# A change to a kernel

A Trainium2 kernel in raw Bass. Each change is traced through the code before it is run; then its result is given, and at the end why.

## The inputs

From the reference program:

~~~python
D_MODEL = 1024
BATCH = 1
SEQ = 256
DEPTH = 1
HG_HEADS = 8
HG_DK = 128
HG_DV = D_MODEL // HG_HEADS
HG_CHUNK = 32
NSA_HEADS = 8
NSA_GROUPS = 2
NSA_REP = NSA_HEADS // NSA_GROUPS
NSA_DK = 128
NSA_DV = 128
CMP_BLOCK = 32
CMP_STRIDE = 16
CMP_HIDDEN = 128
SLC_BLOCK = 64
SLC_TOPK = 16
WINDOW = 512
Q_BLOCK = 64
FORCE_SCORE = 1e4
REL_BUCKETS = 32
REL_MAX_DIST = 128
N_GROUPS = 4
EXP_PER_GROUP = 8
N_EXPERTS = N_GROUPS * EXP_PER_GROUP
TOPK_IN_GROUP = 2
D_EXPERT = D_MODEL // 2
MOE_BLOCK = 128
ALPHA = (2 * DEPTH) ** 0.25
BETA = (8 * DEPTH) ** -0.25
SPLITS = (HG_HEADS * HG_DK, HG_HEADS * HG_DK, HG_HEADS * HG_DV, HG_HEADS * HG_DV,
          NSA_HEADS * NSA_DK,
          NSA_GROUPS * NSA_DK, NSA_GROUPS * NSA_DV,
          NSA_GROUPS * NSA_DK, NSA_GROUPS * NSA_DV,
          NSA_GROUPS * NSA_DK, NSA_GROUPS * NSA_DV,
          3 * NSA_HEADS, D_MODEL, D_MODEL)
D_IN = sum(SPLITS)
N_MEM = 256
HEAD_DIM = 64
ATT_HEADS = 4
CONV_WIDTH = 384
def setup_inputs(seed=0):
    out = dict(first_inputs(seed))
    for name, value in second_inputs(seed + 1).items():
        if name != "x":
            out[name + "_2"] = value
    return out
def setup_inputs(seed=0):
    import zlib
    import numpy as np
    out = dict(_drawn_inputs(seed))
    spreads = {}
    factors = {'b_in': 4.49,
     'hg_lb_logits': 2.859,
     'hg_norm_w': 3.356,
     'cmp_pos_k': 8.0,
     'cmp_w1_k': 3.097,
     'cmp_b1_k': 64.0,
     'cmp_pos_v': 7.038,
     'cmp_b1_v': 8.0,
     'router_grp_b': 8.0,
     'router_exp_b': 3.375,
     'norm_mem_g_2': 8.0,
     'conv_b_2': 25.287,
     'conv_ln_b_2': 51.697,
     'k_k_2': 43.848,
     'lnx_g_2': 13.402,
     'lnx_b_2': 64.0,
     'conv_ln_g_2': 8.0,
     'k_a_2': 2.706,
     'norm_ffn_g_2': 6.839,
     'r_k_2': 2.795}
    for name, (base, spread) in spreads.items():
        noise = np.random.default_rng([zlib.crc32(name.encode()), seed]).standard_normal(out[name].shape)
        drawn = base * np.exp(spread * noise) if base else spread * noise
        out[name] = __import__('jax').numpy.asarray(drawn.astype(out[name].dtype))
    for name, factor in factors.items():
        out[name] = (out[name] * factor).astype(out[name].dtype)
    return out
~~~

## The kernel

This version passes the check below. Parts that the changes do not touch are left out, as marked.

~~~python
from contextlib import ExitStack
import numpy as np
import concourse.bass as bass
from concourse import mybir
F32 = mybir.dt.float32
ALU = mybir.AluOpType
ACT = mybir.ActivationFunctionType
AX = mybir.AxisListType
P = 128
D = 1024
KC = D // P
T = 256
# ... lines 13 to 65 left out
def scan_masks():
# ... lines 67 to 71 left out
    for d, late in enumerate((i < j, i > j)):
# ... lines 73 to 82 left out
VA = dict(b=0, mg=52, l0=68, l1=76, hgn=84, nmix=92, nmem=100, nffn=108)
VB = dict(mu0=0, mu1=12, w0=24, a0=30, kk=36, ka=39, rk=42, lxg=45, lxb=48, cb=51, cg=54, cbb=57, b1k=60, b1v=61)
# ... lines 85 to 99 left out
PLAN2 = [("h3T", 4), ("in2", 6), ("in2b", 2), ("w0", 2), ("w1", 2), ("gg", 2), ("a0", 2), ("a1", 2),
         ("kks", 1), ("vt", 2), ("ca", 1), ("kkb", 2), ("bon", 2), ("qa", 1), ("matt", 14),
         ("y2", 4), ("gnv", 2), ("gnb", 2), ("h4T", 8), ("scoreT", 1), ("aff", 1), ("affT", 1), ("rankT", 1)]
def build(nc, A, out):
    with ExitStack() as ctx:
# ... lines 105 to 107 left out
        def S(name):
            if name not in sems:
                sems[name] = ctx.enter_context(nc.semaphore(name))
            return sems[name]
# ... lines 112 to 160 left out
        def kxn(src, c0, n=512):
# ... lines 162 to 166 left out
        for i in (0, 2):
            w.append(("ada", kxn(A["ada_w"], 512 * i), (8, 512), None))
        for i in range(2):
            w.append(("q", kxn(wi, 512 * i), (8, 512), None))
        for i in (1, 3):
            w.append(("ada", kxn(A["ada_w"], 512 * i), (8, 512), None))
        late_ada = 4
        for name, c0, n, biased in (("f", 1024, 2, 0), ("v", 2048, 2, 1), ("g", 3072, 2, 1),
                                    ("nq", 4096, 2, 0), ("kvc", 5120, 1, 0), ("kvs", 5632, 1, 1),
                                    ("kvw", 6144, 1, 1)):
            for i in range(n):
                c = c0 + 512 * i
                w.append((name, kxn(wi, c), (8, 512), bi[:, c:c + 512] if biased else None))
                if n == 2:
                    w.append(("ada", kxn(A["ada_w"], 512 * late_ada), (8, 512), None))
                    late_ada += 1
        w.append(("gate", kxn(wi, 6656, 24), (8, 24), bi[:, 6656:6680]))
        for s in "kv":
            w.append(("cw1", A[f"cmp_w1_{s}"].rearrange("(i d) h -> d i h", d=P), (32, 128), None))
        w.append(("cw2", None, (2, 128), None))
        for i, c0 in enumerate((6680, 7192, 7704, 8216)):
            w.append(("mg", kxn(wi, c0), (8, 512), None))
        for s in ("w_br_hg", "w_br_nsa"):
            for i in range(2):
                w.append(("br", kxn(A[s], 512 * i), (8, 512), None))
        for c in range(2):
            w.append(("wout", kxn(A["w_out"], 512 * c), (8, 512), None))
        w.append(("router", None, (8, 36), None))
        w.append(("mem", None, (16, 256), None))
# ... lines 196 to 198 left out
        for i in IN2:
            w.append(("in2", kxn(A["w_in_2"], 512 * i), (8, 512), None))
        w.append(("up2", None, (3, 384), None))
        for i in range(2):
            w.append(("wout2", kxn(A["w_out_2"], 512 * i), (8, 512), None))
        w.append(("router2", pxk(A["w_router_2"]), (8, 16), None))
# ... lines 205 to 230 left out
        ada_tiles = [n for n, t in enumerate(w) if t[0] == "ada"]
# ... lines 232 to 236 left out
        biased = [i for i, t in enumerate(w) if t[3] is not None]
# ... lines 238 to 294 left out
        rstd = st[:, 140:142]
# ... lines 296 to 315 left out
        for h in range(HEADS):
            if h + 1 < HEADS:
                hg += [("update", h + 1, r) for r in range(2)]
            if h % 2 == 0:
                hg.append(("gate", h // 2, 0))
            hg.append(("out", h, 0))
# ... lines 322 to 328 left out
        for h in range(HEADS):
# ... lines 330 to 334 left out
            if 0 < h < HEADS - 2:
                nsa.append(("gate", h + 2, 0))
            nsa.append(("out", h, 2))
# ... lines 338 to 393 left out
        SG = [c3(3840), ring[:, wide + 1242:wide + 2010].rearrange("p (a b) -> p a b", a=3)]
        AA = [c3(4608), PF[:, 9:12]]
        KKs = c3(17792)
        TMc = AR[:, 18560:18816]
        VTOK = v3(AR[:, 7680:8448], TT)
        late4, late5 = ((N2 - 1 + k) % RING * TILE for k in (2, 3))
        lags = ring[:, late4:late4 + 12 * 284].rearrange("p (g n) -> p g n", g=12)
        tapc = AR[:, 20352:20448]
        taps = [v3(a, n) for a, n in ((AR[:, 11904:13184], 40), (ring[:, wide - 1920:wide - 128], 56))]
        front = [AR[:, 8448:11136], ring[:, late5:late5 + 2688]]
        KKIN, PIN, KIN, PEND, KEND = ([v3(f[:, o:o + 384], 3) for f in front] for o in (0, 1152, 1536, 1920, 2304))
        RIN = [[v3(f[:, 384 + 384 * i:768 + 384 * i], 3) for i in range(2)] for f in front]
        BI, BP, CUM = PEND, KEND, PIN
        RHS = [v3(AR[:, 11136:11904], HEADS6), v3(ring[:, late5 + 2688:late5 + 3456], HEADS6)]
        PP = [v3(AR[:, o:o + 576], HEADS6) for o in (14208, 15552)]
        PTOK, PR_ = [a[:, :, 0:64] for a in PP], [a[:, :, 64:96] for a in PP]
        KTOK = [AR[:, 14784:15168], AR[:, 15168:15552]]
        WU = [v3(ring[:, late4 + 768 * d:late4 + 768 * d + 768], HEADS6) for d in range(2)]
        GB = [v3(ring[:, late4 + 1536 + 768 * d:late4 + 2304 + 768 * d], NC4) for d in range(2)]
        small = [ring[:, wide - 1920 + 192 * i:wide - 1728 + 192 * i] for i in range(11)]
        DG = [v3(ring[:, late4 + 3072:late4 + 3840], NC4), v3(ring[:, wide + 192:wide + 960], NC4)]
        ATM, BT, KR, X, XT = (small[2 * i:2 * i + 2] for i in range(5))
        OM = [small[10], ring[:, late5 + 3456:late5 + 3648]]
        PONE = [ring[:, late4 + 3840:late4 + 4032], ring[:, late5 + 3840:late5 + 4032]]
# ... lines 418 to 423 stand in the diff
            return s if d == 0 else NC4 - 1 - s
        def unit(h):
            return (h % 2) * 3 + h // 2
        def block32(ap, c, u):
            return ap[32 * c:32 * c + 32, 32 * u:32 * u + 32]
        def b4(ap):
            return ap.rearrange("p (b n) -> p b n", b=4)
        def b6(ap):
            return ap.rearrange("p (a n) -> p a n", a=HEADS6)
        def dbanks(d):
            return ps[:, 2048 * d:2048 * d + 2048].rearrange("p (b n) -> p b n", b=4)
        def dbank(d, b, o, n):
            return ps[:, 2048 * d + 512 * b + o:2048 * d + 512 * b + o + n]
        def msk(name, d=None, rows=P):
# ... lines 438 to 443 stand in the diff
        HT1 = arena(4)[:, 0:512]
        HT2, hid2 = vv[:, 0:512], vv[0:64, 512:1024]
        gateR2 = v4(cst[:, 128:384], TT, 4)
        YE, rows2 = hTs[:, 1024:1536], hTs[:, 1536:2048]
        onehot2 = v3(cst[:, 384:448], TT)
        fg = (low[:, 0:512], low[:, 512:1024])
        up_at = [ring[:, (N2 + m) % RING * TILE:(N2 + m) % RING * TILE + TILE] for m in range(3)]
        up_at += [AR[:, 8192:12288], AR[:, 4096:8192]]
        up_at += [ring[:, (N2 + m) % RING * TILE:(N2 + m) % RING * TILE + TILE] for m in range(3, 6)]
        up_slots = [v3(a, 4) for a in up_at]
        down_slots = [v3(AR[:, o:o + TILE], 4) for o in (12288, 16384)]
        third_slot = v3(low[:], 4)
        third_loaded, third_before = loaded[(N2 - 1) % RING], load_count(N2 - 1)
        up_loaded = [S(f"up{k}_loaded") for k in range(4)]
        down_loaded = [S(f"down{k}_loaded") for k in range(2)]
        aff, rank = v3(st[:, 72:104], TT), v3(st[:, 202:234], TT)
        amax, asum = st[:, 104:106], st[:, 106:108]
        work, sel = (hTs[0:NE2, 256 * i:256 * i + 256] for i in (2, 3))
        top8 = hTs[0:NE2, 1024:1032]
        mmax, msum = st[:, 166:174], st[:, 190:198]
        kark, c2rk = st[:, 174:177], st[:, 111:114]
        def mprob(h):
            return v3(AR[:, 14208 + 512 * h:14720 + 512 * h], TT)
        def mprobT(h):
# ... lines 468 to 474 left out
        def _(sp):
            sp.dma_start(x, A["x"].rearrange("(t p) d -> p t d", p=P)).then_inc(S("x_loaded"), 16)
            def plain_tile(n):
# ... lines 478 to 484 left out
                if name == "cw2":
                    for i, s in enumerate("kv"):
# ... lines 487 to 493 left out
                elif name == "up2":
                    for i, s in enumerate(("decay_up_2", "iclr_up_2", "gate_up_2")):
# ... lines 496 to 511 left out
            def given_back(at, i=None):
                e, kind = order[at]
# ... lines 514 to 517 left out
            order = [(0, 0), (0, 1)]
            for e in range(1, 12):
                order += [(e, 0), (e, 1), (e - 1, 2)]
            for at in range(23):
# ... lines 522 to 529 left out
                tile1(*order[at], at)
            with sp.Fori(0, NE1 // 4 - 2) as i:
                for at in range(23, 35):
                    given_back(at - RING, i)
                    e, kind = order[at]
                    tile1(i * 4 + e, kind, at)
            sp.wait_ge(S("up_full"), 4 * (NE1 - 1))
            tile1(NE1 - 1, 2, 3 * NE1 - 1)
            for n in range(R2, N2):
                plain_tile(n)
            def up_tile(e, m, k):
                src = pxk(A[("w_e_gate_2", "w_e_up_2")[m % 2]][e])[:, 4 * (m // 2):4 * (m // 2) + 4, :]
                sp.dma_start(up_slots[k], src).then_inc(up_loaded[k // 2], 16)
            def down_tile(e, m):
                src = pxk(A["w_e_down_2"][e][m * 512:(m + 1) * 512, :])
                sp.dma_start(down_slots[m], src).then_inc(down_loaded[m], 16)
            def third_tile(e):
                src = pxk(A["w_e_down_2"][e][0:512, :])
                sp.dma_start(third_slot, src).then_inc(third_loaded, 16)
            sp.wait_ge(S("cu_ready"), 1)
            for j, q in LAGS[0:10]:
                sp.dma_start(lags[32 * j:32 * j + 32, q::4, :], CU[32 * q:32 * q + 32, :, j:j + 284])\
                    .then_inc(S("lags_loaded"), 16)
            tile_read(sp, N2 - RING)
# ... lines 554 to 559 stand in the diff
                tile_read(sp, N2 + m - RING)
                up_tile(0, m, m)
            up_tile(0, 3, 3)
            down_tile(0, 0)
            sp.wait_ge(S("mix_ready"), 2)
            sp.wait_ge(S("strips_added"), 4)
            up_tile(1, 0, 4)
            for m in range(1, 4):
                tile_read(sp, N2 + 2 + m - RING)
                up_tile(1, m, 4 + m)
            is_full(sp, J("rankT"))
            third_tile(1)
            def ups(turn, e, half):
                for m in range(2 * half, 2 * half + 2):
                    sp.wait_ge(S("up2_tiles"), turn * 8 + (2 * e + half + 1 + UP0))
                    up_tile(turn * 4 + (e + 2), m, 4 * (e % 2) + m)
            def downs(turn, e):
                j = e % 4
                if j == 0:
                    sp.wait_ge(S("down2_tiles"), turn * 8 + (2 * e + 2))
                    down_tile(turn * 4 + (e + 1), 1)
                    down_tile(turn * 4 + (e + 2), 0)
                elif j == 1:
                    sp.wait_ge(S("down2_tiles"), turn * 8 + (2 * e + 2))
# ... lines 584 to 606 left out
        def _(pool):
# ... lines 608 to 616 left out
            asked = [0]
            def rsqrt(dst, src):
                asked[0] += 1
                pool.wait_ge(S("variance_ready"), asked[0])
                half = C("mhalf").to_broadcast([P, src.shape[1]])
                nc.gpsimd.tensor_tensor(dst, src, half, ALU.pow).then_inc(S("rstd_ready"), 1)
            def halves(order=(0, 1)):
                for t in order:
                    rsqrt(rstd[:, t:t + 1], rstd[:, t:t + 1])
# ... lines 626 to 634 left out
            for k, s in (("kk", "k_k_2"), ("ka", "k_a_2"), ("rk", "r_k_2"), ("lxg", "lnx_g_2"), ("lxb", "lnx_b_2"),
                         ("cb", "conv_b_2"), ("cg", "conv_ln_g_2"), ("cbb", "conv_ln_b_2"), ("b1k", "cmp_b1_k"),
                         ("b1v", "cmp_b1_v")):
                vectors.append((1, VB[k], rows(s)))
# ... lines 639 to 659 left out
            def bias_rows(dst, h0, count, name):
                for t in range(TT):
                    src = bass.AP(relrow.tensor, 255 - P * t + P * 2 * T * h0,
                                  [[2 * T - 1, P], [P * 2 * T, count], [1, T]])
# ... lines 664 to 696 left out
            for t in (0, 0, 1, 1):
                rsqrt(rstd[:, t:t + 1], rstd[:, t:t + 1])
# ... lines 699 to 745 left out
            for i, (o, n) in enumerate(((0, 40), (40, 56))):
# ... lines 747 to 766 left out
            for p, pair in enumerate(PAIRS):
                for lev, m in enumerate(MERGES):
                    for d, t in pair:
                        mask = mid(msk(f"mergeT{m}_", d), HEADS6)
                        if lev == 0:
                            pool.wait_ge(S("prod_out"), 8 * p + d + 1)
                            ptt(b6(XT[d]), b6(ATM[d]), mask, ALU.mult).then_inc(S("om_out"), 1)
                            pool.wait_ge(S("om_out"), 14 * p + 2 * d + 1)
                            ptt(b6(XT[d]), b6(XT[d]), mid(msk("eye32"), HEADS6), ALU.add)\
                                .then_inc(S("om_out"), 1)
                        else:
                            if lev >= 2:
                                pool.wait_ge(S("lev_full"), 16 * p + 4 * (lev - 2) + d + 1)
                            ptt(b6(OM[d]), b6(ATM[d]), mask, ALU.mult).then_inc(S("om_out"), 1)
                for d, t in pair:
                    pool.wait_ge(S("prep_ready"), 4 * p + 2 + d + 1)
                    if p:
                        pool.wait_ge(S("rg_out"), 4 * p - 2 + 2 * d)
                    ptt(DG[d].rearrange("p c (a n) -> p c a n", a=3),
                        msk("eye64").unsqueeze(1).unsqueeze(1).to_broadcast([P, NC4, 3, 64]),
                        last(decc[d].rearrange("p a c -> p c a"), 64), ALU.mult).then_inc(S("om_out"), 1)
                if not p:
                    pool.wait_ge(S("mixer_inputs"), 3)
                    ptt(CV, CV, mid(CS[:, 0, :], 3), ALU.mult).then_inc(S("mixer_inputs"), 1)
                for d in range(2):
# ... lines 792 to 800 stand in the diff
                pool.wait_ge(S("turned2"), count)
                for t in range(TT):
                    ins = nc.gpsimd.tensor_copy(gateR2[:, t], mid(gatep[:, t, cols], 4))
                ins.then_inc(S("gate_ready"), 1)
            with pool.Fori(0, (NE2 - 1) // 3) as i:
                for j in range(3):
                    pool.wait_ge(S("picked2"), i * 3 + (j + 1))
                    nc.gpsimd.tensor_copy(onehot2, onep[:, :, bass.ds(i * 96 + CAP * (j + 1), CAP)])\
                        .then_inc(S("onehot2_ready"), 1)
                    gate_columns(bass.ds(i * 96 + CAP * j, CAP), i * 3 + (j + 1))
            gate_columns(slice(CAP * (NE2 - 1), CAP * NE2), NE2)
            pool.wait_ge(S("down2_tiles"), 2 * (NE2 - 3) + 1)
            for half in range(2):
                load(fg[half], A["final_norm_g_2"][0, 512 * half:512 * half + 512].partition_broadcast(P), "fg_loaded")
            halves()
        @block.scalar
        def _(act):
            act_n = [0]
            def link(ins):
                act_n[0] += 1
                ins.then_inc(S("act_step"), 1)
                act.wait_ge(S("act_step"), act_n[0])
            def ident_bias(dst, src, bias):
                return nc.scalar.activation(dst, src, ACT.Identity, bias=bias)
# ... lines 825 to 829 left out
            for j in (0, 2):
                act.wait_ge(S("modc_ready"), j // 2 + 1)
                is_full(act, jH(j))
                for i in range(2):
                    k = 2 * j + i
                    ins = nc.scalar.activation(hT[:, k, :], v3(bank(jH(j)), 2)[:, i, :], ACT.Identity,
                                               bias=modc[:, k:k + 1], scale=modc[:, 8 + k:9 + k])
# ... lines 837 to 839 left out
            for i, r in enumerate(VROWS):
# ... lines 841 to 856 left out
            for i, c in enumerate(REL_PARTS):
# ... lines 858 to 875 left out
            nc.scalar.activation(E[:], B[:], ACT.Exp, scale=-1.0).then_inc(S("forget_out"), 1)
# ... lines 877 to 921 left out
            def heads_turned(j):
                is_full(act, jOHT(j))
                for i in range(2):
                    ins = nc.scalar.activation(OHT[:, 2 * j + i, :], v3(bank(jOHT(j)), 2)[:, i, :], ACT.Copy,
                                               scale=col(0, VA["hgn"] + 2 * j + i))
# ... lines 927 to 965 left out
            for j in range(4):
                is_full(act, J("memT", j))
                for i in range(2):
                    ins = nc.scalar.activation(memT[:, 2 * j + i, :], v3(bank(J("memT", j)), 2)[:, i, :], ACT.Copy,
                                               scale=col(0, VA["nmem"] + 2 * j + i))
                frees(ins, J("memT", j))
            act.wait_ge(S("modc_ready"), 3)
            for j in (0, 2):
                is_full(act, J("h2T", j))
                for i in range(2):
                    k = 2 * j + i
                    ins = nc.scalar.activation(hT[:, k, :], v3(bank(J("h2T", j)), 2)[:, i, :], ACT.Identity,
                                               bias=modc2[:, k:k + 1], scale=modc2[:, 8 + k:9 + k])
# ... lines 979 to 1046 left out
            link(nc.scalar.activation(arena(0)[:, 1024:2048], last_sums, ACT.Copy, accum_out=mv[:, 1, 0:1]))
            link(nc.scalar.activation(mv[:, 1, 1:2], mv[:, 1, 0:1], ACT.Copy, scale=-1.0 / 1024))
# ... lines 1049 to 1055 left out
            for j in (0, 2):
                is_full(act, J("h3T", j))
                for i in range(2):
                    ins = nc.scalar.activation(hT[:, 2 * j + i, :], v3(bank(J("h3T", j)), 2)[:, i, :], ACT.Copy,
                                               scale=col(0, VA["nmix"] + 2 * j + i))
# ... lines 1061 to 1085 left out
            def decays(p, d):
# ... lines 1087 to 1089 left out
                nc.scalar.activation(KKIN[d], BP[d], ACT.Exp, scale=-DECAY)
                nc.scalar.activation(RIN[d][p], BI[d], ACT.Exp, scale=-DECAY)
                nc.scalar.activation(KIN[d], BI[d], ACT.Exp, scale=DECAY)
                nc.scalar.activation(decc[d], decc[d], ACT.Exp, scale=-DECAY).then_inc(S("decay_exps"), 1)
# ... lines 1094 to 1114 left out
            def mexp(h):
                act.wait_ge(S("mem_scores"), h + 1)
                for t in range(TT):
                    ins = nc.scalar.activation(mprob(h)[:, t, :], v3(bank(jM(f"S{h}")), TT)[:, t, :], ACT.Exp,
                                               bias=mmax[:, 2 * h + t:2 * h + t + 1], scale=0.125,
# ... lines 1120 to 1138 left out
            frees(nc.scalar.activation(TMc, bank(jM("CM"), 256), ACT.Copy, scale=1.0 / 384), jM("CM"))
# ... lines 1140 to 1144 left out
            frees(nc.scalar.activation(CS[:, 0, :], bank(jM("CR"), 256), ACT.Sqrt, bias=C("eps_conv"),
                                       scale=1.0 / 384), jM("CR"))
            for p, pair in enumerate(PAIRS):
                for d, t in pair:
                    act.wait_ge(S("tok_full"), 6 * p + 3 * d + 1)
                    nc.scalar.copy(RHS[d][:, :, 0:64], v3(dbank(d, 2, 0, 384), 6)).then_inc(S("tok_out"), 1)
                    for i, (b, dst) in enumerate(((3, PTOK[d]), (0, b6(KTOK[d])))):
# ... lines 1152 to 1156 left out
                for lev in range(4):
                    for d, t in pair:
                        act.wait_ge(S("lev_full"), 16 * p + 4 * lev + 2 + d + 1)
                        nc.scalar.copy(X[d], dbank(d, 3, 192, 192)).then_inc(S("x_out"), 1)
                for d, t in pair:
                    for i in range(2):
                        act.wait_ge(S("rhs_full"), 6 * p + 2 + 2 * d + i + 1)
                        nc.scalar.activation(WU[d][:, 3 * i:3 * i + 3, :], v3(dbank(d, 1 + i, 0, 384), 3), ACT.Copy,
                                             scale=-1.0).then_inc(S("solve_out"), 1)
                if p + 1 < len(PAIRS):
                    act.wait_ge(S("mixer_inputs"), 4)
                    for c in range(3):
                        ins = nc.scalar.activation(MIX[:, 2 + c, :], CV[:, c, :], ACT.Silu, bias=col(1, VB["cbb"] + c),
                                                   scale=col(1, VB["cg"] + c))
                    ins.then_inc(S("mixer_acts"), 1)
                    for d, t in PAIRS[p + 1]:
                        decays(p + 1, d)
                else:
                    nc.scalar.activation(st[0:1, 236:237], ident[0:1, 0:1], ACT.Sqrt)
                for s in range(NC4):
                    n = NC4 * p + s
                    for d, t in pair:
                        if n == 2 * NC4 - 1:
                            continue
                        act.wait_ge(S("step_full"), 2 * n + d + 1)
                        nc.scalar.copy(HS[d][(n + 1) % 2], v3(dbank(d, chunk_at(d, s), 192, 192), 3))\
                            .then_inc(S("state_out"), 1)
                for d in range(2):
                    act.wait_ge(S("y_out"), 2 * p + d + 1)
                    if p:
                        act.wait_ge(S("strips_added"), d + 1)
                    nc.scalar.copy(b4(part[:, 512 * d:512 * d + 512]), dbanks(d)[:, :, 0:P])\
                        .then_inc(S("strips_out"), 1)
            for t in (1, 0):
                j = J("gnv", 1 - t)
# ... lines 1192 to 1197 stand in the diff
                frees(nc.scalar.activation(hT[:, k, :], bank(J("h4T", k), 256), ACT.Copy,
                                           scale=nffn8[:, k:k + 1]), J("h4T", k))
            nc.scalar.activation(st[0:1, 236:237], ident[0:1, 0:1], ACT.Exp)
            is_full(act, J("scoreT"))
            frees(nc.scalar.copy(scoreT, bank(J("scoreT"), T)), J("scoreT"))
            act.wait_ge(S("route_step"), 2)
            nc.scalar.activation(aff, aff, ACT.Exp).then_inc(S("route_exp"), 1)
            is_full(act, J("affT"))
            frees(nc.scalar.copy(work, bank(J("affT"), T, NE2)), J("affT"))
            act.wait_ge(S("router_bias_loaded"), 48)
            def gathered(turn, e):
                act.wait_ge(S("picked2"), turn * 4 + (e + 1))
                nc.scalar.copy(rows2, ps[:, 1536:2048]).then_inc(S("rows2_out"), 1)
            def units(turn, e, last=False):
                u = ps[:, (e % 2) * 512:(e % 2) * 512 + 512]
                act.wait_ge(S("up2_tiles"), turn * 8 + (2 * e + 2 + UP0))
                nc.scalar.activation(hid2, u[0:64], ACT.Silu).then_inc(S("silu2_ready"), 1)
                if not last:
                    gathered(turn, e + 1)
                act.wait_ge(S("turned2"), turn * 4 + (e + 2))
                nc.scalar.copy(HT2, u).then_inc(S("hidT_ready"), 1)
                act.wait_ge(S("down2_tiles"), turn * 8 + (2 * e + 2))
                nc.scalar.copy(YE, ps[:, 1024:1536]).then_inc(S("ye_ready"), 1)
            gathered(0, 0)
# ... lines 1222 to 1230 left out
        def _(pe):
# ... lines 1232 to 1256 left out
            def chunk_pair(name, i, wt, c0, src):
                products(job(name, i), wt, c0, src)
            def products(j, wt, c0, src, turned=None, halves=(0, 1)):
                for c in halves:
                    for k in range(KC):
                        if turned and c == 0 and k % 2 == 0:
                            is_out(pe, J(turned, k // 2))
                        ins = mm(bank(j)[:, c * 256:c * 256 + 256], wt[:, k, c0 + c * P:c0 + (c + 1) * P],
                                 src[:, k, :], k == 0, k == KC - 1)
                if 1 in halves:
                    fills(ins, j)
            def token_half(name, i, wt, c0, n, src, t, bias=None, o=None, j=None):
                j = job(name, i) if j is None else j
                o = bank(j, n) if o is None else o
                if bias is not None:
                    mm(o, ones_row, bias, True, False)
                for k in range(KC):
                    ins = mm(o, src[:, k, t * P:(t + 1) * P], wt[:, k, c0:c0 + n], bias is None and k == 0, k == KC - 1)
                return ins, j
            def transposes(name, src, strided=False):
                for j in range(4):
                    b = job(name, j)
                    for c in range(2):
                        for t in range(TT):
                            k = 2 * j + c
# ... lines 1282 to 1292 stand in the diff
                                                  src[:, t, k::KC] if strided else src[:, t, k * P:(k + 1) * P], ident)
                        if i == TT - 1 and k % per == per - 1:
                            fills(ins, js[k // per])
            pe.wait_ge(S("constants_loaded"), 16)
            pe.wait_ge(S("slide_ready"), 1)
            def modulation(j, i, c, first, last):
                n = tile("ada")
                for k in range(KC):
                    q = k % 4
                    ins = mm(bank(j)[32 * q:32 * q + 32, :], c[:, k, 7 - i:39 - i], slot(n, (8, 512))[:, k, :],
                             first and k < 4, last and k >= 4)
                return ins
            def mod_rows(name, i0):
                for i in range(2):
                    j = job(name, i)
                    fills(mm(bank(j), C("fold")[:, i0 + i:i0 + i + 1].to_broadcast([P, P]), mod2), j)
            def turned_pair(name):
                for i in range(2):
                    b, j = job(name, i), i + 2 * (name == "hTb")
                    for c in range(2):
                        for t in range(TT):
                            k = 2 * j + c
                            ins = nc.tensor.transpose(bank(b)[:, c * 256 + t * P:c * 256 + (t + 1) * P],
                                                      xn[:, t, k * P:(k + 1) * P], ident)
# ... lines 1317 to 1342 left out
            for i in range(2):
                q_tiles.append(slot(tile("q"), (8, 512)))
# ... lines 1345 to 1351 left out
            for i, r in enumerate(VROWS):
# ... lines 1353 to 1362 left out
            for i, c in enumerate(REL_PARTS):
# ... lines 1364 to 1499 left out
            def scores(h):
# ... lines 1501 to 1506 left out
                for t in range(TT):
                    j = start(jS(h, 1 + t))
                    n = P * (t + 1)
                    for i, k in enumerate((ks, kw)):
                        ins = mm(bank(j)[:, i * n:(i + 1) * n], NQ[:, h, t * P:(t + 1) * P], k[:, g, 0:n])
                    fills(ins, j)
            def weigh(h):
# ... lines 1514 to 1516 left out
                for i, p in enumerate((prob(h, 0, 1), prob(h, 0, 2), prob(h, 0, 0), prob(h, 1, 0))):
# ... lines 1518 to 1525 left out
                if 0 < h < HEADS - 2:
                    if h % 2 == 0:
                        n_mg.append(tile("mg"))
# ... lines 1529 to 1540 left out
                for t in range(TT):
                    for i, (a, b) in enumerate(parts[t]):
# ... lines 1543 to 1553 left out
            for h in range(HEADS):
                if h + 1 < HEADS:
                    scores(h + 1)
                if h == 0:
                    n_mg.append(tile("mg"))
# ... lines 1559 to 1572 left out
            for t in range(TT):
                for half in range(2):
                    if t == 0 and half == 1:
                        n_out.append(tile("wout"))
# ... lines 1577 to 1666 left out
            def place_rows(turn, at):
                pe.wait_ge(S("rows1_out"), turn + (at + 1))
                pe.sem_inc(S("level_begun"), 1)
                for k in range(4):
                    for half, o in enumerate((512 * (at % 2), 1536)):
# ... lines 1672 to 1691 left out
            def up(turn, at, pos):
# ... lines 1693 to 1696 left out
                for f in range(4):
                    if late or at > 0:
                        pe.wait_ge(S("hid_ready"), turn * 4 + (4 * (at - 1) + f + 1))
                    for half, wt in enumerate((a, b)):
# ... lines 1701 to 1717 left out
            def up_compact(turn, at, pos):
                wt = []
                for m in (0, 1):
                    arrived1(turn, pos + m)
                    wt.append(tile_at1(pos + m, (8, 512)))
# ... lines 1723 to 1841 left out
            half_transposes("h3T", xn2, "mix_normed", 4)
# ... lines 1843 to 1995 left out
            def merge_first(p, d, lev):
# ... lines 1997 to 2003 left out
                ins.then_inc(S("lev_full"), 1)
            def merge_second(p, d, lev):
# ... lines 2006 to 2011 left out
                ins.then_inc(S("lev_full"), 1)
# ... lines 2013 to 2033 left out
            for i in range(2):
                wout2.append(slot(tile("wout2"), (8, 512)))
# ... lines 2036 to 2083 left out
            for p, pair in enumerate(PAIRS):
# ... lines 2085 to 2125 left out
                    ins = mm(bank(j)[:, 2 * c:2 * c + 2], c3(3072)[:, c, t * P:(t + 1) * P], msk("bone")[:, 0:P:64])
                fills(ins, j)
            def spread(t):
                pe.wait_ge(S("squares_ready"), 5 - t)
                j = gnb_jobs[1 - t]
                for c in range(3):
                    for par in range(2):
                        o = 6 * t + 2 * c + par
                        ins = mm(bank(j)[64 * par:64 * par + 64, c * P:(c + 1) * P], kkr[:, o:o + 1].to_broadcast([P, 64]),
                                 ident)
                fills(ins, j)
            project(1, 1, 4, 5)
            pe.wait_ge(S("y_out"), 4)
            pe.wait_ge(S("strips_out"), 4)
            variance(1)
            project(0, 1, 4, 5)
            variance(0)
            project(0, 0, 4, 5)
            spread(1)
            project(1, 0, 4, 5)
            spread(0)
            pe.wait_ge(S("mix_ready"), 1)
            for i in range(2):
                fills(*project(i, 1, 5, KC))
# ... lines 2150 to 2156 stand in the diff
            for k in range(KC):
                is_out(pe, J("h4T", k))
                q, o = k % 4, 16 * (k - k % 2)
                ins = mm(bank(j)[32 * q:32 * q + 32, 0:T], flat[:, o:o + 32], hT[:, k, :], k < 4, k > 3)
            fills(ins, j)
            is_out(pe, J("scoreT"))
            j = job("aff")
            for t in range(TT):
                ins = mm(bank(j)[:, 16 * t:16 * t + 16], scoreT[:, t * P:(t + 1) * P], C("fold16"))
            fills(ins, j)
            pe.wait_ge(S("place_ready"), 2)
            j = job("affT")
            for t in range(TT):
                ins = nc.tensor.transpose(bank(j, rows=NE2)[:, t * P:(t + 1) * P], aff[:, t, :], ident)
            fills(ins, j)
            assert J("affT") % BANKS < 4 and J("rankT") % BANKS < 4
            for b in range(4, 8):
                is_out(pe, max(q for q in range(turn[0]) if q % BANKS == b))
            for b in range(4, 8):
                nc.tensor.matmul(ps[:, b * 512:b * 512 + 512], ident, x[:, (b - 4) // 2, b % 2 * 512:b % 2 * 512 + 512],
                                 start=True, stop=True, skip_group_check=True)
            pe.wait_ge(S("place_ready"), 3)
            j = job("rankT")
            for t in range(TT):
# ... lines 2181 to 2186 left out
            def pick2(turn, e):
                pe.wait_ge(S("onehot2_ready"), turn * 4 + (e + 1))
                for half in range(2):
                    for t in range(TT):
                        q = 2 * half + t
                        ins = mm(ps[32 * q:32 * q + 32, 1536:2048], onehot2[:, t], xf[:, t, 512 * half:512 * half + 512])
                ins.then_inc(S("picked2"), 1)
            def place_rows2(turn, e):
                pe.wait_ge(S("rows2_out"), turn * 4 + (e + 1))
                pe.sem_inc(S("level_begun"), 1)
                for k in range(4):
                    for half, o in enumerate((512 * (e % 2), 1536)):
# ... lines 2199 to 2201 left out
            def up2(turn, e, halves=(0, 1)):
                pe.wait_ge(S("xe_ready"), turn * 4 + (e + 1))
                n, u = CAP * (e % 4), ps[:, (e % 2) * 512:(e % 2) * 512 + 512]
                for half in halves:
                    wt = []
                    for g in range(2):
                        k = 4 * (e % 2) + 2 * half + g
                        pe.wait_ge(up_loaded[k // 2], turn * 64 + (32 * (e // 2 + 1) + (32 if k < 2 else 0)))
                        wt.append(up_slots[k])
# ... lines 2211 to 2283 left out
        def _(dve):
# ... lines 2285 to 2299 left out
            def rsqrt(ins):
                say(ins, "variance_ready")
                dve.wait_ge(S("rstd_ready"), said["variance_ready"])
# ... lines 2303 to 2307 left out
            def roots_asked():
                return said["variance_ready"]
            def layer_norm(dst, src, name):
                for t in range(TT):
                    half_stats(src, t)
                    say(ts(rstd[:, t:t + 1], mv[:, t, 1:2], 1e-5, None, ALU.add), "variance_ready")
                for t in range(TT):
                    dve.wait_ge(S("rstd_ready"), roots_asked() - 1 + t)
                    ts(dst[:, t, :], src[:, t, :], mv[:, t, 0:1], rstd[:, t:t + 1], ALU.subtract, ALU.mult)\
                        .then_inc(S(name), 1)
            def affine_norm(dst, gain, shift, name):
                for t in range(TT):
                    half_stats(dst, t)
                    say(ts(rstd[:, t:t + 1], mv[:, t, 1:2], 1e-5, None, ALU.add), "variance_ready")
# ... lines 2322 to 2324 left out
                dve.wait_ge(S("rstd_ready"), roots_asked())
                for t in range(TT):
                    ins = stt(dst[:, t, :], dst[:, t, :], rstd[:, t:t + 1], shift, ALU.mult, ALU.add)
                say(ins, name)
            def mod_columns(j, dst, shift, scale):
                is_full(dve, j)
                cp(dst[0], shift)
                ins = ts(dst[1], scale, 1.0, None, ALU.add)
# ... lines 2333 to 2396 left out
            def rows_added(name, i, dst, row):
                n = [n for n, t in enumerate(w) if t[0] == name][i]
# ... lines 2399 to 2465 left out
            def heads_asked(i):
# ... lines 2467 to 2470 left out
                root_at[i] = roots_asked()
            def heads_scaled(i):
                dve.wait_ge(S("rstd_ready"), root_at[i])
# ... lines 2474 to 2549 left out
            def rms_norm(dst, src, name, finish=None, view=None):
                for t in range(TT):
# ... lines 2552 to 2554 left out
                    link(stt(rstd[:, t:t + 1], mv[:, t, 0:1], mv[:, t, 0:1], mv[:, t, 1:2], ALU.mult, ALU.add))
                    say(ts(rstd[:, t:t + 1], rstd[:, t:t + 1], 1e-6, None, ALU.add), "variance_ready")
                for t in range(TT):
                    dve.wait_ge(S("rstd_ready"), roots_asked() - 1 + t)
                    ins = ts(dst[:, t], (src if view is None else view)[:, t], rstd[:, t:t + 1], None, ALU.mult)
# ... lines 2560 to 2575 left out
            for t in range(TT):
# ... lines 2577 to 2581 left out
                say(ts(rstd[:, t:t + 1], mv[:, t, 1:2], 1e-5, None, ALU.add), "variance_ready")
                link(stt(x[:, t, :], x[:, t, :], mv[:, t, 0:1], lnr[:, 0, :], ALU.subtract, ALU.mult))
                dve.wait_ge(S("rstd_ready"), roots_asked())
                link(stt(x[:, t, :], x[:, t, :], rstd[:, t:t + 1], lnr[:, 1, :], ALU.mult, ALU.add))
                half_stats(x, t)
                say(ts(rstd[:, t:t + 1], mv[:, t, 1:2], 1e-5, None, ALU.add), "variance_ready")
                dve.wait_ge(S("rstd_ready"), roots_asked())
                ts(h2[:, t, :].rearrange("p (k a) -> p a k", k=KC), x[:, t, :].rearrange("p (a k) -> p a k", k=KC),
                   mv[:, t, 0:1], rstd[:, t:t + 1], ALU.subtract, ALU.mult).then_inc(S("h2_ready"), 1)
# ... lines 2591 to 2717 left out
            say(ts(rstd[:, 0:1], mv[:, 0, 1:2], 1e-5, None, ALU.add), "variance_ready")
            dve.wait_ge(S("ln2_loaded"), 32)
            def affine(t, after):
                dve.wait_ge(S("rstd_ready"), after)
                say(stt(x[:, t, :], x[:, t, :], rstd[:, t:t + 1], lnr2[:, 1, :], ALU.mult, ALU.add), "x2_ready")
            def mean_square(t):
                dve.wait_ge(S("squared"), t + 2)
                say(ts(rstd[:, t:t + 1], mv[:, t, 0:1], 1.0 / 1024, 1e-6, ALU.mult, ALU.add), "variance_ready")
            def normed(t):
                dve.wait_ge(S("rstd_ready"), roots_asked())
                ts(xn2[:, t, :], x[:, t, :], rstd[:, t:t + 1], None, ALU.mult).then_inc(S("mix_normed"), 1)
            link(stt(x[:, 0, :], summed[:, 0, :], mv[:, 0, 0:1], lnr2[:, 0, :], ALU.subtract, ALU.mult))
            affine(0, roots_asked())
            dve.wait_ge(S("squared"), 1)
            say(ts(rstd[:, 1:2], mv[:, 1, 0:1], 1.0 / 1024, 1e-5, ALU.mult, ALU.add), "variance_ready")
            link(stt(x[:, 1, :], summed[:, 1, :], mv[:, 1, 1:2], lnr2[:, 0, :], ALU.add, ALU.mult))
            mean_square(0)
            affine(1, roots_asked() - 1)
# ... lines 2736 to 2869 left out
            for p, pair in enumerate(PAIRS):
# ... lines 2871 to 2885 left out
                for lev in range(4):
                    for d, t in pair:
                        dve.wait_ge(S("lev_full"), 16 * p + 4 * lev + d + 1)
# ... lines 2889 to 2929 left out
                ins.then_inc(S("squares_ready"), 1)
                said["squares_ready"] += 1
            dve.wait_ge(S("y_out"), 4)
            for t in (1, 0):
                tk = slice(t * P, (t + 1) * P)
                tt(YY[:, :, tk], YY[:, :, tk], GG[:, :, tk], ALU.mult)
            for t in (1, 0):
                root = kkr[:, 6 * t:6 * t + 6]
                is_out(dve, J("gnv", 1 - t))
                say(nc.vector.reciprocal(root, root), "squares_ready")
            for t in (1, 0):
                tk = slice(t * P, (t + 1) * P)
                j = J("gnb", 1 - t)
                is_full(dve, j)
                carried(tt(YY[:, :, tk], YY[:, :, tk], v3(bank(j, 384), 3), ALU.mult), j)
                say(tt(MIX[:, 5:8, tk], YY[:, :, tk], BON[:, :, tk], ALU.add), "mix_ready")
            dve.wait_ge(S("strips_added"), 4)
            def second_residual(t, i):
                j = J("y2", 2 * i + 1 - t)
                is_full(dve, j)
                c = slice(512 * i, 512 * i + 512)
                carried(tt(x[:, t, c], x[:, t, c], bank(j), ALU.add), j)
                link(nc.vector.bn_stats(bns[:, t, i, :], x[:, t, c]))
            def mean_square2(t):
# ... lines 2954 to 2972 stand in the diff
                frees(ts(hT[:, k, :], bank(J("h4T", k), 256), nffn8[:, k:k + 1], None, ALU.mult), J("h4T", k))
            j = J("aff")
            is_full(dve, j)
            link(nc.vector.tensor_reduce(amax, v3(bank(j, 32), TT), AX.X, ALU.max))
            ins = tt(aff, v3(bank(j, 32), TT), last(amax, NE2), ALU.subtract)
            carried(ins, j)
            dve.sem_inc(S("route_step"), 1)
            dve.wait_ge(S("route_exp"), 2)
            link(nc.vector.tensor_reduce(asum, aff, AX.X, ALU.add))
            link(nc.vector.reciprocal(asum, asum))
            say(tt(aff, aff, last(asum, NE2), ALU.mult), "place_ready")
            is_out(dve, J("affT"))
            for r in range(CAP // 8):
                link(nc.vector.max(out=top8, in_=work))
                link(nc.vector.match_replace(out=work, in_to_replace=top8, in_values=work, imm_value=-1.0))
            link(ts(work, work, 0.0, None, ALU.is_lt))
            ones2 = C("scan", NE2)[:, 1:2].to_broadcast([NE2, T])
            link(nc.vector.tensor_tensor_scan(sel, ones2, work, 0.0, ALU.mult, ALU.add))
            say(tt(sel, sel, work, ALU.mult), "place_ready")
            j = J("rankT")
            is_full(dve, j)
            tt(onehot2, last(v3(bank(j, 32), TT)[:, :, 0], CAP), mid(C("ekey"), TT), ALU.is_equal)\
                .then_inc(S("onehot2_ready"), 1)
            carried(cp(rank, v3(bank(j, 32), TT)), j)
# ... lines 2997 to 3003 left out
            def gathered(turn, e):
                dve.wait_ge(S("xe_full"), turn * 4 + (e + 1))
                xe = XE[:, :, CAP * (e % 4):CAP * (e % 4) + CAP]
                for half, o in enumerate((512 * (e % 2), 1536)):
# ... lines 3008 to 3023 left out
            link(stt(rstd[:, 0:1], mv[:, 0, 0:1], mv[:, 0, 0:1], mv[:, 0, 1:2], ALU.mult, ALU.add))
            say(ts(rstd[:, 0:1], rstd[:, 0:1], 1e-6, None, ALU.add), "variance_ready")
            dve.wait_ge(S("squared"), 4)
            say(ts(rstd[:, 1:2], mv[:, 1, 0:1], 1.0 / 1024, 1e-6, ALU.mult, ALU.add), "variance_ready")
            dve.wait_ge(S("fg_loaded"), 32)
            for t in range(TT):
                dve.wait_ge(S("rstd_ready"), roots_asked() - 1 + t)
                for half in range(2):
                    b, c = 4 + 2 * t + half, slice(half * 512, half * 512 + 512)
                    stt(x[:, t, c], ps[:, b * 512:b * 512 + 512], rstd[:, t:t + 1], fg[half], ALU.mult, ALU.mult)\
# ... lines 3034 to 3063 left out
~~~

## The check

Each version is built for the chip and then run in the instruction-level simulator with its race detector on. The run must end, and the outputs must be finite and agree with the reference within bounds. A version can fail by a data race, a semaphore race, a deadlock, NaN or inf, wrong values, a read of memory that it has not written, or a refusal by the build. The simulator fills memory that was never written with NaN and refuses most reads of bytes that still belong to an earlier tile.

## Change 1, to the kernel above

~~~diff
--- before.py
+++ after.py
@@ -418,6 +418,7 @@
         HS = [[v3(vv[:, 384 * d + 192 * i:384 * d + 192 * i + 192], 3) for i in range(2)] for d in range(2)]
         decc = [v3(st[:, 48:60], 3), v3(st[:, 178:190], 3)]
         shift0, kkr = st[:, 60:72], st[:, 202:214]
+        router_roots = []
         part = AR[:, 4096:5120]
         PAIRS = (((0, 0), (1, 1)), ((0, 1), (1, 0)))
         def chunk_at(d, s):
@@ -438,6 +439,7 @@
             a, n = MSK[name if d is None else f"{name}{d}"]
             return brow[0:rows, a:a + n]
         xf = v3(arena(0), TT)
+        xf_strands, x_strands = xf.rearrange("p t (k a) -> p t a k", k=KC), x.rearrange("p t (a k) -> p t a k", k=KC)
         onep, gatep = v3(arena(1)[:, 0:1024], TT), v3(arena(1)[:, 1024:2048], TT)
         XE = v3(hTs[:, 0:1024], KC)
         gateR = v4(arena(4)[:, 1536:1792], TT, 4)
@@ -554,6 +556,7 @@
             up_tile(0, 0, 0)
             is_out(sp, jM("O1"))
             sp.wait_ge(S("conv_centred"), 2)
+            sp.wait_ge(S("lev_full"), 1)
             down_tile(0, 1)
             sp.wait_ge(S("y_out"), 4)
             for m in range(1, 3):
@@ -792,9 +795,10 @@
                     cols = slice(512 * d, 512 * d + 512)
                     pool.wait_ge(S("strips_out"), 2 * p + d + 1)
                     if p:
-                        pool.wait_ge(S("mix_ready"), 2)
+                        pool.wait_ge(S("mix_ready"), 1)
                     ptt(x[:, p, cols], x[:, p, cols], part[:, cols], ALU.add).then_inc(S("strips_added"), 1)
             halves((1, 0))
+            router_roots.append(asked[0])
             all_out(pool, "h4T", 8)
             pool.wait_ge(S("onehot_ready"), 2)
             def gate_columns(cols, count):
@@ -1192,6 +1196,11 @@
                 is_full(act, j)
                 frees(nc.scalar.activation(kkr[:, 6 * t:6 * t + 6], bank(j, 6), ACT.Sqrt, bias=C("eps_group"),
                                            scale=1.0 / 64), j)
+            act.wait_ge(S("rstd_ready"), router_roots[0] - 1)
+            nc.scalar.activation(xf_strands[:, 1], x_strands[:, 1], ACT.Copy, scale=rstd[:, 1:2]).then_inc(S("xf_ready"), 1)
+            act.wait_ge(S("rstd_ready"), router_roots[0])
+            nc.scalar.activation(xf_strands[:, 0, :, 4:8], x_strands[:, 0, :, 4:8], ACT.Copy, scale=rstd[:, 0:1])\
+                .then_inc(S("xf_ready"), 1)
             act.wait_ge(S("router_bias_loaded"), 48)
             for k in range(0, KC, 2):
                 is_full(act, J("h4T", k))
@@ -1282,11 +1291,13 @@
                             ins = nc.tensor.transpose(bank(b)[:, c * 256 + t * P:c * 256 + (t + 1) * P],
                                                       src[:, t, k::KC] if strided else src[:, t, k * P:(k + 1) * P], ident)
                     fills(ins, b)
-            def half_transposes(name, src, ready, n, strided=False, order=(0, 1)):
+            def half_transposes(name, src, ready, n, strided=False, order=((0, 1), (1, 2)), beside=None):
                 js = [job(name, j) for j in range(n)]
                 per = KC // n
-                for i, t in enumerate(order):
-                    pe.wait_ge(S(ready), i + 1)
+                for i, (t, count) in enumerate(order):
+                    pe.wait_ge(S(ready), count)
+                    if beside and i == 1:
+                        pe.wait_ge(S(beside[0]), beside[1])
                     for k in range(KC):
                         o = (k % per) * 256 + t * P
                         ins = nc.tensor.transpose(bank(js[k // per])[:, o:o + P],
@@ -2150,7 +2161,7 @@
             pe.wait_ge(S("mix_ready"), 2)
             for i in range(2):
                 fills(*project(i, 0, 5, KC))
-            half_transposes("h4T", xf, "xf_ready", 8, order=(1, 0))
+            half_transposes("h4T", xf, "xf_ready", 8, order=((1, 1), (0, 2)), beside=("mix_normed", 3))
             n = tile("router2")
             j = job("scoreT")
             flat = slot(n, (8, 16)).rearrange("p k n -> p (k n)")
@@ -2954,19 +2965,15 @@
                 link(nc.vector.bn_aggr(mv[:, t, :], bns[:, t].rearrange("p c s -> p (c s)")))
                 link(stt(rstd[:, t:t + 1], mv[:, t, 0:1], mv[:, t, 0:1], mv[:, t, 1:2], ALU.mult, ALU.add))
                 say(ts(rstd[:, t:t + 1], rstd[:, t:t + 1], 1e-6, None, ALU.add), "variance_ready")
-            def normed2(t):
-                dve.wait_ge(S("rstd_ready"), roots_asked())
-                ts(xf.rearrange("p t (k a) -> p t a k", k=KC)[:, t], x.rearrange("p t (a k) -> p t a k", k=KC)[:, t],
-                   rstd[:, t:t + 1], None, ALU.mult).then_inc(S("xf_ready"), 1)
             for i in range(2):
                 dve.wait_ge(S("strips_added"), 3 + i)
                 second_residual(1, i)
             mean_square2(1)
-            normed2(1)
             second_residual(0, 0)
             second_residual(0, 1)
             mean_square2(0)
-            normed2(0)
+            dve.wait_ge(S("rstd_ready"), roots_asked())
+            ts(xf_strands[:, 0, :, 0:4], x_strands[:, 0, :, 0:4], rstd[:, 0:1], None, ALU.mult).then_inc(S("mix_normed"), 1)
             dve.wait_ge(S("router_bias_loaded"), 48)
             for k in range(1, KC, 2):
                 is_full(dve, J("h4T", k))
~~~

### Trace

1. The hunks in order:
 - A Python list `router_roots` is created.
 - Views `xf_strands` and `x_strands` are made over `xf` (arena(0)) and `x`.
 - SP gains `sp.wait_ge(S("lev_full"), 1)` before `down_tile(0, 1)`, which writes AR 16384:20480.
 - Pool's wait before the second strip pass drops from `mix_ready` 2 to 1, and `asked[0]` is recorded after `halves((1, 0))`.
 - ACT gains two scaled copies x→xf, each incrementing `xf_ready`.
 - `half_transposes` takes (t, count) pairs and an optional second semaphore.
 - The h4T call uses `((1, 1), (0, 2))` and `("mix_normed", 3)`.
 - DVE loses `normed2`; it keeps strands 0:4 of tile 0, incrementing `mix_normed`.

2. `router_roots`. Is it filled before `router_roots[0]` is read? The append stands in `def _(pool)`, and the read in `def _(act)`, which follows `@block.scalar` later in the text. With bodies traced in text order, the element exists. `asked[0]` goes up by one per `rsqrt`, and `halves((1, 0))` makes two calls: the t=1 root is number N-1 and the t=0 root is number N, where N = `router_roots[0]`. ACT waits N-1 before using `rstd[:, 1:2]` and N before using `rstd[:, 0:1]`. The pairing is right.

3. Does DVE ask in that order? `mean_square2(1)` says `variance_ready`, then `mean_square2(0)` does. Pool's first call waits for the first and takes column 1; its second waits for the second and takes column 0. DVE no longer waits for `rstd_ready` between the two, so two requests may be outstanding. Pool waits with an exact count for each, and the requests write different columns of `rstd`, so neither is lost or confused. DVE's final wait is `roots_asked()`, which equals N.

4. Views. xf is split "(k a)", with k = 8 and a = 128, so element (a, k) lies at 128k + a. Strands 4:8 are xf columns 512 to 1023 and strands 0:4 are 0 to 511, so ACT and DVE write disjoint bytes of tile 0. x is split "(a k)", element 8a + k; the reads interleave but are only reads. Both sides have shape [128, 128, 4] for tile 0, and [128, 128, 8] for tile 1. The mapping is that of the removed `normed2`, so the values agree. ACT taking a [P,1] pointer scale with Copy is already done with `nffn8[:, k:k + 1]`, and the Trainium skill's ScalarE page allows per-partition scale operands. SBUF is read and written, in fp32.

5. Does ACT read a finished x? `x[:, 1, c]` is written by `carried(tt(x...))`, read by `link(nc.vector.bn_stats(...))`, and then feeds `bn_aggr` and `variance_ready`. Pool waits for that, and ACT waits for Pool's `rstd_ready`. The chain covers both halves of tile 1 before the first copy, and both halves of tile 0 before the second. While ACT reads x tile 1, DVE's `second_residual(0, ·)` writes x tile 0 only, and `mean_square2(0)` writes `mv[:, 0]` and `rstd[:, 0:1]`; ACT reads column 1. No shared bytes.

6. Could ACT overwrite old contents of arena(0) still wanted? The former first write came on DVE after `mean_square2(1)` and before `second_residual(0, 0)`. ACT's write needs that same `variance_ready` increment, which follows all the DVE work formerly ahead of `normed2(1)`, VectorE being a strict FIFO as the Trainium skill's TensorE page states. Through `is_full(dve, j)`, DVE had also met PE's tile 1 projections. PE's tile 0 projections may still be running, exactly as they could be at the old write. For tile 0, all four y2 jobs have been consumed. ACT's write therefore inherits every ordering the old one had.

7. PE's reads. For i=0, t=1, PE waits `xf_ready` ≥ 1, which only ACT's tile 1 copy can make true, since both increments are ACT's in order. For i=1, t=0, it waits `xf_ready` ≥ 2 and `mix_normed` ≥ 3. `mix_normed` comes from `normed(t)`, once for each tile, and h3T's default order waits 1 then 2. The new DVE instruction makes it 3. Could an earlier increment reach 3? Printed lines show only `normed` and the new operation; the calls of `normed` are left out, but xn2 has two tiles. Both halves of tile 0 are therefore present before transposition. `pick2` reads xf later on PE, after the same waits.

8. The default `((0, 1), (1, 2))` reproduces the old tile and count, i+1. `fills` still fires at `i == TT - 1`, and `per` is 1 for h4T, so each job is filled after t=0 is transposed.

9. Deadlock around ACT. ACT now waits for root N ahead of its h4T evacuations. That root needs both tile 0 y2 jobs. PE fills those after `mix_ready` 2, which needs `gnb`, which needs the roots of `gnv`. ACT's gnv copies stand before the new waits, and its strip copies stand before those. PE allocates the eight h4T jobs after y2, and y2 is released by DVE, not by ACT. DVE's even/odd sharing of h4T starts after its xf write. No cycle.

10. Pool's weaker `mix_ready` wait. For p=1 the instruction reads `part[:, cols]` and updates `x[:, 1, cols]`. Data in `part` is covered by `strips_out` 2p+d+1. DVE's work between mix_ready 1 and 2 writes `YY`, `MIX[:, 5:8]` for tile 0 and reads `BON`; x is not touched until `dve.wait_ge(S("strips_added"), 4)`. Did `part` depend on the second `mix_ready`? ACT fills it without any `mix_ready` wait, so bytes there were already free. Who relied on `strips_added` implying the second? SP's `up_tile(1, 0, 4)`, writing AR 4096:8192, waits `mix_ready` 2 itself. PE waits 2 itself too. Only shared-port timing changes, and the skill's SBUF page calls that blocking, not corruption. `mix_ready` has increments from DVE alone, in order.

11. SP's wait on `lev_full` ≥ 1. PE increments it in `merge_first` and `merge_second`, and DVE already waits on value 16p + 4lev + d + 1, so 1 is the first merge. Does the first merge need a later SP transfer? `wout2` and `router2` tiles are issued by `plain_tile` up to N2 earlier, and the printed lag transfers precede. What follows on SP is expert weights, whose use comes after h4T. An added wait cannot remove an order, and the increments come from one queue.

12. Later rewriting. x and `rstd` are rewritten by DVE at the end, after expert work that depends on PE's h4T transposes, hence on ACT's `xf_ready`. ACT's reads are covered.

13. Weighing. No fault was found. The riskiest access is ACT's write of xf tile 1 in place of DVE's, closed by `act.wait_ge(S("rstd_ready"), router_roots[0] - 1)` through Pool's `variance_ready` wait. What remains is a left-out extra `mix_normed` increment or an unusual body order. The forecast is a pass.

Verdict before the run: it passes the check (chance of passing: 89 in 100).

### Result

The version passed the check. It also gave the right result on a Trainium2 chip.

## Why change 1 passed

A near version failed with a semaphore race:

~~~text
SemaphoreRace: DVE (I-10134) increments semaphore 222:xf_ready from 1 to 2 and is not ordered after PE (I-7558)'s wait for it >= 1, which can be met by Activation (I-1762) (incremented it to 1) and also by this update: on hardware the wait may pass after either.
~~~

From that version to this one:

~~~diff
--- before.py
+++ after.py
@@ -1292,9 +1292,11 @@
                                                       src[:, t, k::KC] if strided else src[:, t, k * P:(k + 1) * P], ident)
                     fills(ins, b)
-            def half_transposes(name, src, ready, n, strided=False, order=((0, 1), (1, 2))):
+            def half_transposes(name, src, ready, n, strided=False, order=((0, 1), (1, 2)), beside=None):
                 js = [job(name, j) for j in range(n)]
                 per = KC // n
                 for i, (t, count) in enumerate(order):
                     pe.wait_ge(S(ready), count)
+                    if beside and i == 1:
+                        pe.wait_ge(S(beside[0]), beside[1])
                     for k in range(KC):
                         o = (k % per) * 256 + t * P
@@ -2160,5 +2162,5 @@
             for i in range(2):
                 fills(*project(i, 0, 5, KC))
-            half_transposes("h4T", xf, "xf_ready", 8, order=((1, 1), (0, 3)))
+            half_transposes("h4T", xf, "xf_ready", 8, order=((1, 1), (0, 2)), beside=("mix_normed", 3))
             n = tile("router2")
             j = job("scoreT")
@@ -2972,5 +2974,5 @@
             mean_square2(0)
             dve.wait_ge(S("rstd_ready"), roots_asked())
-            ts(xf_strands[:, 0, :, 0:4], x_strands[:, 0, :, 0:4], rstd[:, 0:1], None, ALU.mult).then_inc(S("xf_ready"), 1)
+            ts(xf_strands[:, 0, :, 0:4], x_strands[:, 0, :, 0:4], rstd[:, 0:1], None, ALU.mult).then_inc(S("mix_normed"), 1)
             dve.wait_ge(S("router_bias_loaded"), 48)
             for k in range(1, KC, 2):
~~~

The weakest point is PE's first wait, `pe.wait_ge(S(ready), count)` with `xf_ready` ≥ 1, because tile 0's strands now come from two engines. In this version both printed `xf_ready` increments are ACT's, in queue order: the tile 1 copy, then strands 4:8 of tile 0. Only the first can take the count to 1. DVE's strands 0:4 are counted on `mix_normed` instead, and PE waits for it separately with `pe.wait_ge(S(beside[0]), beside[1])`, at 3, on the second trip.

The near version let DVE's `ts(...)` increment `xf_ready` too, with tile 0 waiting for 3. DVE waits for tile 0's root, not for PE's wait or ACT's tile 1 copy, so its increment could meet PE's wait ≥ 1 while tile 1 was unfinished. The message names this: DVE's update is "not ordered after PE (I-7558)'s wait for it >= 1", which ACT's increment was meant to meet.

`mix_normed` does not repeat the fault. PE's earlier waits on it, 1 and 2, stand at `half_transposes("h3T", xn2, "mix_normed", 4)`. DVE's third increment follows `is_full(dve, j)` on y2 jobs that PE fills later in its queue. The rule behind the message: an increment that could meet a wait meant for another must be ordered after that wait, or after the increments that the wait counted.

The trace in hindsight. The forecast was right. Step 7 decided it: both `xf_ready` increments are ACT's in order, and `mix_normed` 3 stands for DVE's part. Step 7 left one check out: whether DVE's third `mix_normed` increment is ordered after PE's h3T waits for 1 and 2, or after the increments that they counted. The y2 `is_full` closes that.

Step 2 rests on the bodies being traced in text order. Steps 6, 7, 9 and 11 lean partly on left-out lines: earlier users of arena(0), the calls of `normed`, the bodies of `carried` and `project`, and the merges. The pass settles these for the checker. The chip's right result was reported separately and is one observation, not a proof of every ordering.

To carry over. When a tile's production is split between two engines, check whether one engine's increment can meet a consumer's earlier wait meant for the other; if nothing orders it after that wait or after the increments that the wait counted, count it on a semaphore whose earlier waits are already passed.
